# A change to a kernel

A Trainium2 kernel in raw Bass. Each change is traced through the code before it is run; then its result is given, and at the end why.

## The inputs

From the reference program:

~~~python
D_MODEL = 1024
BATCH = 1
SEQ = 256
DEPTH = 2
CTX_LEN = 256
GRID_W = 64
MLA_HEADS = 4
QK_NOPE = 64
QK_ROPE = 32
V_DIM = 64
Q_LORA = 256
KV_LORA = 128
ATTN_W = MLA_HEADS * V_DIM
Q_BLOCK = 128
ROPE_BASE = 10000.0
AXIS_DIM = QK_ROPE // 2
AXIS_FREQS = AXIS_DIM // 2
CONV_W = 256
CONV_K = 31
FOURIER_W = 256
FOURIER_GROUPS = 4
FOURIER_GDIM = FOURIER_W // FOURIER_GROUPS
SGU_W = 256
SGU_GROUPS = 4
SGU_GDIM = SGU_W // SGU_GROUPS
CHUNK = 128
MIX_W = ATTN_W + CONV_W + FOURIER_W + SGU_W
Q_OFF = 0
KV_OFF = Q_OFF + Q_LORA
ROPE_OFF = KV_OFF + KV_LORA
CONV_OFF = ROPE_OFF + QK_ROPE
FOUR_OFF = CONV_OFF + 2 * CONV_W
SGU_OFF = FOUR_OFF + FOURIER_W
GATE_OFF = SGU_OFF + 2 * SGU_W
IN_DIM = GATE_OFF + MIX_W
RMS_EPS = 1e-6
LN_EPS = 1e-5
N_MIX_HEADS = 16
HEAD_DIM = D_MODEL // N_MIX_HEADS
N_HEADS_DIL = 6
DILATED_PAIRS = ((128, 1), (512, 4), (2048, 16))
N_HEADS_DIFF = 4
DIFF_QK_DIM = HEAD_DIM // 2
N_HEADS_SB = 6
D_IN = sum(IN_SIZES)
D_FF = 2816
NORM_EPS = 1e-6
def setup_inputs(seed=0):
    out = dict(first_inputs(seed))
    for name, value in second_inputs(seed + 1).items():
        if name != "x":
            out[name + "_2"] = value
    return out
def setup_inputs(seed=0):
    import zlib
    import numpy as np
    out = dict(_drawn_inputs(seed))
    spreads = {}
    factors = {'ctx': 4.5,
     'b_ada': 3.865,
     'norm_g': 5.325,
     'q_norm_g': 8.0,
     'kv_norm_g': 8.0,
     'conv_b': 8.0,
     'conv_ln_g': 8.0,
     'conv_ln_b': 35.131,
     'b_pw': 25.939,
     'b_fourier': 23.341,
     'sgu_ln_g': 8.0,
     'sgu_ln_b': 8.0,
     'diff_subln_gain_2': 14.577}
    for name, (base, spread) in spreads.items():
        noise = np.random.default_rng([zlib.crc32(name.encode()), seed]).standard_normal(out[name].shape)
        drawn = base * np.exp(spread * noise) if base else spread * noise
        out[name] = __import__('jax').numpy.asarray(drawn.astype(out[name].dtype))
    for name, factor in factors.items():
        out[name] = (out[name] * factor).astype(out[name].dtype)
    return out
~~~

## The kernel

This version passes the check below. Parts that the changes do not touch are left out, as marked.

~~~python
from contextlib import ExitStack
import numpy as np
import concourse.bass as bass
from concourse import mybir
F32 = mybir.dt.float32
F32R = mybir.dt.float32r
ACT = mybir.ActivationFunctionType
ALU = mybir.AluOpType
AXX = mybir.AxisListType.X
P = 128
D = 1024
KD = D // P
T = 256
TT = 512
# ... lines 15 to 17 left out
NOPE = 64
ROPE = 32
QK = NOPE + ROPE
# ... lines 21 to 24 left out
FG_DIM = 64
# ... lines 26 to 50 left out
    def done(self, stage, *key):
        s = self.sem(stage)
        self.counts[stage] = self.counts.get(stage, 0) + 1
        self.table[(stage,) + key] = self.counts[stage]
        return s, 1
    def at(self, stage, *key):
        return self.sem(stage), self.table.get((stage,) + key, 1)
def constants():
# ... lines 59 to 61 left out
    ident = np.eye(P, dtype=f)
# ... lines 63 to 66 left out
    scale = 1.0 / np.sqrt(T * FG_DIM)
# ... lines 68 to 88 left out
    out["k_base"] = np.concatenate([ident, ones, heads2, ntri, -ones, pick, add4, swap4, full, gap, dft_d, dft_n, rope], 1).astype(f)
# ... lines 90 to 106 left out
def projection_banks():
    out = []
    for L in range(2):
        names = [(n, j) for n in "agq" for j in range(2)] + [("kv",), ("kr",)]
        names += [(n, j) for n in "fu" for j in range(2)]
        names += [("v", t) for t in range(4 if L == 0 else 2)] + [("gate", j) for j in range(8)]
        out.append({(n if len(n) > 1 else n[0]): (i + (0 if L else 1)) % 4 for i, n in enumerate(names)})
    return out
PB = projection_banks()
ADA_START = [(0, s) for s in (0, 4, 2, 6)]
ADA_LATER = [(0, 8), (0, 10)] + [(1, s) for s in range(0, 8, 2)]
ADA_NEXT = [(1, 8), (1, 10)]
ADA_PAIRS = ADA_START + ADA_LATER + ADA_NEXT
# ... lines 120 to 126 stand in the diff
             ((10, 12), "qk", (7, 9)), ((13, 14), "v", (3, 4)), ((15, 18), "qk", (10, 13)), ((16, 19), "qk", (11, 14)), ((17, 20), "qk", (12, 15)), ((21, 22), "v", (5, 6))]
PROJ2, PB2 = [], {}
for s, (_, kind, blocks) in enumerate(MIX_SLOTS):
    if kind == "qk":
        PROJ2 += [(2 * s + q, kind, (b,), (0, 1)) for q, b in enumerate(blocks)]
# ... lines 132 to 139 left out
def program(nc, I, out, table):
    ctx = ExitStack()
    with ctx:
# ... lines 143 to 145 left out
        done, at = M.done, M.at
# ... lines 147 to 151 left out
        X = sb("residual", [P, 2, D])
        KB = sb("const_base", [P, C_FIRST])
        vec = sb("vectors", [P, 3, P])
        vT = sb("vectors_T", [P, 3, P])
        ada = sb("ada", [P, 2, 24, 2])
        adag = sb("ada_gain", [P, KD, 2])
        stat = sb("stat", [P, 64])
        eps = sb("eps", [P, 4])
        gain_row = sb("gain_row", [P, D])
        ytmp = sb("scaled_out", [P, 2, 512])
# ... lines 162 to 171 left out
        hT, hL = twins("hT", [P, KD, TT], "hT_low", [P, KD, TT], first)
# ... lines 173 to 175 left out
        GB = gate_row[:, :, :]
# ... lines 177 to 234 left out
        ident, ones = KB[:, C_ID:C_ID + P], KB[:, C_ONES:C_ONES + P]
# ... lines 236 to 242 left out
        B = [ctx.enter_context(nc.psum_tensor(f"bank{i}", [P, 512], F32)) for i in range(8)]
# ... lines 244 to 247 left out
        def XN(t):
            return xn_blocks[:, (t + 1) % 4, :]
        def x_half(L, t, hf):
            return at("x_added", L, t, hf) if (t, hf) in ADDED[L] else at("x_updated", "b1", L, t, hf)
        def xt(t):
            return X[:, t, :] if t < 2 else XC[:, t - 2, :]
# ... lines 254 to 258 left out
        def add(name, items):
# ... lines 260 to 270 left out
        for L in range(2):
# ... lines 272 to 307 left out
        for L in range(2):
# ... lines 309 to 357 left out
        def _(sp):
# ... lines 359 to 372 left out
            sp.dma_start(KB[:, 0:P], I["k_base"][:, 0:P]).then_inc(M.sem("vec_loaded"), 16)
            sp.dma_start(KB[:, C_PICK:C_FULL], I["k_base"][:, C_PICK:C_FULL]).then_inc(M.sem("vec_loaded"), 16)
            n_first = base[("ffn", 0)]
            for n in range(n_first):
                fill(n, *SLOTS[n])
                if n == WIN[0, 0]:
                    sp.dma_start(KB[:, P:C_PICK], I["k_base"][:, P:C_PICK]).then_inc(M.sem("ones_loaded"), 16)
# ... lines 380 to 401 left out
            for t in range(2):
                for hf in range(2):
                    sp.wait_ge(*at("x_new", 5, t, hf))
                    cut = slice(hf * 512, (hf + 1) * 512)
                    sp.dma_start(out[0].rearrange("(t p) d -> t p d", p=P)[t][:, cut], X[:, t, cut]).then_inc(M.sem("stored"), 16)
# ... lines 407 to 409 left out
        def _(pool):
# ... lines 411 to 431 left out
            def layer(L):
# ... lines 433 to 440 left out
                for t in range(nq // P):
# ... lines 442 to 444 left out
                    pool.tensor_tensor(VN[:, t, :], VN[:, t, :], sgu_row[:, 1, :], ALU.add).then_inc(*done("v_affine", "ready", L, t))
# ... lines 446 to 459 left out
                for t in range(nq // P):
                    for n in range(2):
                        if (t, n) in ADDED[L]:
                            continue
                        pool.wait_ge(*at("out_scaled", "b1", L, t, n))
                        x = xt(t)[:, n * 512:(n + 1) * 512]
                        pool.tensor_tensor(x, x, ytmp[:, n, :], ALU.add).then_inc(*done("x_updated", "b1", L, t, n))
# ... lines 467 to 489 left out
        def _(act):
            A = act.activation
            for t in range(2):
                act.dma_start(X[:, t, :], I["x"][0].rearrange("(t p) d -> t p d", p=P)[t]).then_inc(M.sem("x_loaded"), 16)
# ... lines 494 to 512 left out
            def gate_copy(L, v, hf):
                act.wait_ge(*at("gate_rows", L, v, hf))
                A(GB[:, v, hf * 512:(hf + 1) * 512], B[GATE_BANK[L][v, hf]][:, :], ACT.Copy).then_inc(*done("gate_row_ready", L, v, hf))
            def norm(site, tiles):
                for t in tiles:
                    if site == ("b1", 0):
                        A(XN(t), xt(t), ACT.Square, accum_out=stat[:, t:t + 1]).then_inc(*done("sum_squares", *site, t))
                        act.wait_ge(*at("sum_squares", *site, t))
                        A(stat[:, 8 + t:9 + t], stat[:, t:t + 1], ACT.Sqrt, bias=eps[:, 0:1], scale=1.0 / D).then_inc(*done("rms_ready", *site, t))
                        continue
                    for hf in range(2):
                        act.wait_ge(*x_half(0, t, hf))
                        A(krot, xt(t)[:, hf * 512:(hf + 1) * 512], ACT.Square, accum_out=stat[:, 2 * t + hf:2 * t + hf + 1]).then_inc(*done("sum_squares", *site, t, hf))
                        act.wait_ge(*at("sum_squares", *site, t, hf))
                        if hf == 0:
# ... lines 528 to 541 stand in the diff
                        split_high(1)
                    act.wait_ge(*at("x_T", "b1", L, c))
                    act.wait_ge(*at("ada_ready", L, c // 4))
                    A(hT[:, c, 0:T], B[XB[L][c]][:, 0:T], ACT.Identity, scale=adag[:, c, 0:1], bias=ada[:, L, c, 0:1])
                    A(hT[:, c, T:TT], B[XB[L][c]][:, T:TT], ACT.Identity, scale=adag[:, c, 1:2], bias=ada[:, L, c, 1:2]).then_inc(*done("hT_ready_act", "b1", L, c))
                    if L == 0:
                        act.wait_ge(*at("hT_ready_act", "b1", 0, c))
                        A(hH[:, c, :], hT[:, c, :], ACT.Copy).then_inc(*done("first_high", "input", c))
                        act.wait_ge(*at("hT_ready_dve", "b1", 0, c + 1))
                        A(hH[:, c + 1, :], hT[:, c + 1, :], ACT.Copy).then_inc(*done("first_high", "input", c + 1))
# ... lines 552 to 554 left out
                for j in range(2):
                    act.wait_ge(*at("proj", L, "a", j))
                    if L:
                        act.wait_ge(*at("conv_tap", L - 1, j, CONV_K - 1))
                    else:
                        act.wait_ge(*at("set_up"))
                    src = B[PB[L]["a", j]][:, 0:nq].rearrange("p (s n) -> p s n", n=T)
# ... lines 562 to 567 stand in the diff
                    if L == 0 and j == 0:
                        split_high(6)
                if L:
                    ada_copy(*ADA_NEXT[0])
# ... lines 572 to 577 left out
                act.wait_ge(*at("proj", L, "kv"))
                A(kvp, B[PB[L]["kv"]][:, :], ACT.Copy)
                A(sq[:, 2, :], B[PB[L]["kv"]][:, :], ACT.Square).then_inc(*done("kv_part_ready", L))
# ... lines 581 to 589 left out
                A(rq[:, 0, 0:nq], B[4][:, 0:nq], ACT.Sqrt, bias=eps[:, 2:3], scale=float(QK) / 256).then_inc(*done("q_root", L))
                act.wait_ge(*at("kv_square_sum", L))
                A(rq[:, 1, :], B[5][:, :], ACT.Sqrt, bias=eps[:, 0:1], scale=1.0 / 128).then_inc(*done("kv_root", L))
# ... lines 593 to 621 left out
                A(stat[:, 40:40 + nq // P], stat[:, 33:33 + 2 * (nq // P):2], ACT.Sqrt, bias=eps[:, 1:2]).then_inc(*done("v_root", L))
                act.wait_ge(*at("conv_var", L))
                act.wait_ge(*at("q_latent", L, 1))
                A(rq[:, 0, 0:nq], B[5][:, 0:nq], ACT.Sqrt, bias=eps[:, 1:2], scale=1.0 / 256).then_inc(*done("conv_root", L))
                gate_silu(3)
                gate_silu(4)
                for q in range(2):
                    act.wait_ge(*at("conv_normalised", L, q))
                    A(csg[:, q, 0:nq], cacc[:, q, 0:nq], ACT.Silu, scale=vT[:, L, R_CLG + q:R_CLG + q + 1], bias=vT[:, L, R_CLB + q:R_CLB + q + 1]).then_inc(*done("conv_act", L, q))
# ... lines 631 to 650 left out
                def weights(i):
                    seg, h, par = UNITS[i] + (i % 2,)
                    keys = TT if seg == 0 else T
                    for qt in range(2):
                        act.wait_ge(*at("neg_max", L, seg, h, qt))
                        A(Pm[par][:, qt, 0:keys], B[qt][:, 0:keys], ACT.Exp, bias=stat[:, 16 + 2 * par + qt:17 + 2 * par + qt], accum_out=stat[:, 20 + 2 * par + qt:21 + 2 * par + qt]).then_inc(*done("exp_ready", L, seg, h, qt))
# ... lines 657 to 676 left out
                if L == 0:
                    for v, hf in ((0, 1), (1, 0), (1, 1)):
                        gate_copy(0, v, hf)
                    split_high(23)
                    branch_high(0)
# ... lines 682 to 687 stand in the diff
                    act.wait_ge(s_used, step(U - SPLIT + 1, j, 6))
                A(unit_in(WH, U), unit_source(U), ACT.Copy).then_inc(s_high, 1)
            layer(0)
            layer(1)
            A(stat[:, 60:61], eps[:, 0:1], ACT.Sqrt)
# ... lines 693 to 695 left out
            for t in range(2):
                for hf in range(2):
                    cut = slice(hf * 512, (hf + 1) * 512)
                    act.wait_ge(*x_half(1, t, hf))
                    A(XN2[:, t, cut], X[:, t, cut], ACT.Square, accum_out=stat[:, 2 * t + hf:2 * t + hf + 1]).then_inc(*done("final_squares", t, hf))
                    if hf == 0:
                        act.wait_ge(*at("final_squares", t, 0))
                        A(stat[:, 28 + t:29 + t], stat[:, 2 * t:2 * t + 1], ACT.Identity, bias=eps[:, 0:1], scale=1.0 / D).then_inc(*done("final_squares", t, "scaled"))
                act.wait_ge(*at("final_squares", t, 1))
                A(stat[:, 8 + t:9 + t], stat[:, 2 * t + 1:2 * t + 2], ACT.Sqrt, bias=stat[:, 28 + t:29 + t], scale=1.0 / D).then_inc(*done("final_root", t))
            def x_square(i, t, hf):
                act.wait_ge(*(at("x_new", i - 1, t, hf) if i else at("final_scaled", t, hf)))
                A(XN2[:, t, hf * 512:(hf + 1) * 512], X[:, t, hf * 512:(hf + 1) * 512], ACT.Square, accum_out=stat[:, 2 * t + hf:2 * t + hf + 1]).then_inc(*done("sum_squares", "site", i, t, hf))
            def site_norm(i):
                for hf in range(2):
                    x_square(i, 0, hf)
                for c in range(KD):
                    act.wait_ge(*at("x_T", "site", i, c if c < 4 else 4 + c % 2))
# ... lines 714 to 716 left out
                    A(HH[:, c, :], B[X_BANK[c]][:, half * T:(half + 1) * T], ACT.Copy, scale=vT[:, 2, R_PRE + 8 * i + c:R_PRE + 8 * i + c + 1]).then_inc(*done("input_high", i, c))
# ... lines 718 to 720 left out
                A(stat[:, 8:10], stat[:, 6:8], ACT.Sqrt).then_inc(*done("rms_ready", "site", i))
# ... lines 722 to 727 left out
            def site_tail(i):
                for t in range(2):
# ... lines 730 to 732 left out
                    for hf in range(2):
                        act.wait_ge(*y_out(i, t, hf))
                        A(unread, B[4 + 2 * t + hf][:, :], ACT.Square, accum_out=stat[:, 32 + 2 * t + hf:33 + 2 * t + hf]).then_inc(*done("y_squares", i, t, hf))
                        if hf == 0:
                            act.wait_ge(*at("y_squares", i, t, 0))
                            A(stat[:, 36 + t:37 + t], stat[:, 32 + 2 * t:33 + 2 * t], ACT.Identity, bias=e, scale=by).then_inc(*done("y_squares", i, t, "scaled"))
                    act.wait_ge(*at("y_squares", i, t, 1))
                    A(stat[:, 38 + t:39 + t], stat[:, 33 + 2 * t:34 + 2 * t], ACT.Sqrt, bias=stat[:, 36 + t:37 + t], scale=by).then_inc(*done("y_root", i, t))
# ... lines 741 to 791 left out
            def mix(i, n):
# ... lines 793 to 809 left out
                def fractions(*heads):
# ... lines 811 to 813 left out
                    for h in heads:
                        act.wait_ge(*at("z_part", "abs", n, h))
                        A(ZE[:, h, :], ZE[:, h, :], ACT.Exp, scale=-1.0).then_inc(*done("z_part", "exp", n, h))
# ... lines 817 to 845 left out
                for h in range(N_SB):
                    act.wait_ge(*at("z_part", "exp", n, h))
                    A(ZE[:, h, :], ZE[:, h, :], ACT.Ln, bias=1.0).then_inc(*done("z_part", "ln", n, h))
                projected(22, 24)
                act.wait_ge(*at("ob_part", "copied", n))
                A(unread, unread, ACT.Sqrt, bias=eps[:, 0:1]).then_inc(*done("ob_part", "root", n))
# ... lines 852 to 857 left out
                A(stat[:, 60:61], eps[:, 0:1], ACT.Sqrt)
                for U in range(u0 + 32, u0 + 32 + EARLY):
                    high(U)
            for i, (kind, n) in enumerate(SITES):
# ... lines 862 to 869 left out
        def _(dve):
            TS, STT, TTn, CP = dve.tensor_scalar, dve.scalar_tensor_tensor, dve.tensor_tensor, dve.tensor_copy
            dve.wait_ge(*at("vec_transposed"))
            CP(vT[:, :, :], B[0][:, 0:384].rearrange("p (b n) -> p b n", b=3)).then_inc(*done("vec_T", 0))
            def scale_rows(site, tiles):
                for t in tiles:
                    dve.wait_ge(*at("rms_ready", *site, t))
# ... lines 877 to 883 stand in the diff
                TTn(ada[:, m, b0:b1, :], B[7][:, c:c + 2 * (b1 - b0)].rearrange("p (b v) -> p b v", v=2), vT[:, m, b0:b1].unsqueeze(2).to_broadcast([P, b1 - b0, 2]), ALU.add).then_inc(*done(stage, m))
            def modulation(L, half):
                ab, lo = "p (a b) v -> p a b v", 4 * half
                if L == 0:
                    dve.wait_ge(*at("ada_T", *ADA_START[1 + 2 * half]))
                elif half == 0:
# ... lines 890 to 892 left out
                bias = vT[:, L, 0:16].rearrange("p (a b) -> p a b", a=2)[:, :, lo:lo + 4].unsqueeze(3).to_broadcast([P, 2, 4, 2])
                TTn(ada[:, L, 0:16, :].rearrange(ab, a=2)[:, :, lo:lo + 4, :], rows, bias, ALU.add).then_inc(*done("ada_biased", L, half))
                dve.wait_ge(*at("ada_biased", L, half))
                STT(adag[:, lo:lo + 4, :], ada[:, L, 8 + lo:12 + lo, :], 1.0, vT[:, L, R_NORM + lo:R_NORM + lo + 4].unsqueeze(2).to_broadcast([P, 4, 2]), ALU.add, ALU.mult).then_inc(*done("ada_ready", L, half))
            def split_low(u):
                dve.wait_ge(*at("first_high", "weight", u))
                TTn(first_low(u), first_raw(u), first_high(u).bitcast(F32), ALU.subtract).then_inc(*done("first_low", "weight", u))
# ... lines 900 to 912 stand in the diff
                    dve.wait_ge(*at("ada_ready", L, c // 4))
                    dve.wait_ge(*at("x_T", "b1", L, c))
                    TS(hT[:, c, 0:T], B[XB[L][c]][:, 0:T], adag[:, c, 0:1], ada[:, L, c, 0:1], ALU.mult, ALU.add)
                    TS(hT[:, c, T:TT], B[XB[L][c]][:, T:TT], adag[:, c, 1:2], ada[:, L, c, 1:2], ALU.mult, ALU.add).then_inc(*done("hT_ready_dve", "b1", L, c))
                    if L == 0 and c == 5:
                        split_low(1)
                    if L == 0:
                        for q in (c - 1, c):
                            dve.wait_ge(*at("first_high", "input", q))
                            dve.wait_ge(*at("hT_ready_act" if q % 2 == 0 else "hT_ready_dve", "b1", 0, q))
                            TTn(hL[:, q, :], hT[:, q, :], hH[:, q, :].bitcast(F32), ALU.subtract).then_inc(*done("first_low", "input", q))
# ... lines 924 to 940 left out
                TTn(krot[NOPE:QK, 0:T], B[6][NOPE:QK, 0:T], rcos, ALU.mult).then_inc(*done("key_rope", "cos", L))
                CP(krot[NOPE:QK, T:TT], B[6][NOPE:QK, T:TT]).then_inc(*done("key_rope", "copied", L))
                TTn(ropet[NOPE:QK, 0:T], B[7][NOPE:QK, 0:T], rsin, ALU.mult).then_inc(*done("key_rope", "sin", L))
                dve.wait_ge(*at("key_rope", "cos", L))
                dve.wait_ge(*at("key_rope", "sin", L))
                TTn(krot[NOPE:QK, 0:T], krot[NOPE:QK, 0:T], ropet[NOPE:QK, 0:T], ALU.add).then_inc(*done("key_rope", "ready", L))
# ... lines 947 to 968 left out
                for j in range(2):
                    dve.wait_ge(*at("conv_tap", L, j, CONV_K - 1))
                    STT(cacc[:, j, 0:nq], B[4][:, 0:nq], -1.0 / 256, cacc[:, j, 0:nq], ALU.mult, ALU.add).then_inc(*done("conv_centred", L, j))
# ... lines 972 to 980 left out
                dve.reciprocal(rq[:, 1, :], rq[:, 1, :]).then_inc(*done("inverse", "kv", L))
                dve.wait_ge(*at("inverse", "kv", L))
# ... lines 983 to 986 left out
                for t in range(nt):
                    dve.wait_ge(*at("v_copied", L, t))
                    TS(VN[:, t, :], VN[:, t, :], stat[:, 32 + 2 * t:33 + 2 * t], stat[:, 40 + t:41 + t], ALU.subtract, ALU.mult).then_inc(*done("v_normalised", L, t))
# ... lines 990 to 997 left out
                for j in range(2):
                    dve.wait_ge(*at("conv_square", L, j))
                    TTn(cacc[:, j, 0:nq], cacc[:, j, 0:nq], rq[:, 0, 0:nq], ALU.mult).then_inc(*done("conv_normalised", L, j))
# ... lines 1001 to 1003 left out
                for m in range(2):
                    dve.wait_ge(*at("fourier_out", L, m))
                    dve.wait_ge(*at("sg_ready", L, 4 + m))
                    STT(SG[:, 4 + m, 0:nq], B[4 + m][:, 0:nq], vT[:, L, R_BF + m:R_BF + m + 1], SG[:, 4 + m, 0:nq], ALU.add, ALU.mult).then_inc(*done("four_branch", L, m))
                for m in range(2):
                    dve.wait_ge(*at("conv_out", L, m))
                    STT(SG[:, 2 + m, 0:nq], B[6 + m][:, 0:nq], vT[:, L, R_BPW + m:R_BPW + m + 1], SG[:, 2 + m, 0:nq], ALU.add, ALU.mult).then_inc(*done("conv_branch", L, m))
                for m in range(2):
                    dve.wait_ge(*at("sgu_mixed", L, m))
                    dve.wait_ge(*at("u_gated", L, m))
                    TTn(SG[:, 6 + m, 0:nq], B[4 + m][:, 0:nq], U[:, m, 0:nq], ALU.mult).then_inc(*done("sgu_branch", L, m))
                for j in range(2):
# ... lines 1016 to 1018 left out
                    part = ropet[NOPE:QK, :].rearrange("p (h n) -> p h n", h=2)
                    TTn(qn, qc, rcos.unsqueeze(1).to_broadcast([ROPE, 2, T]), ALU.mult).then_inc(*done("query_rope", "cos", L, j))
# ... lines 1021 to 1023 left out
                    TTn(part, B[j][NOPE:QK, :].rearrange("p (h n) -> p h n", h=2), rsin.unsqueeze(1).to_broadcast([ROPE, 2, T]), ALU.mult).then_inc(*done("query_rope", "sin", L, j))
                    dve.wait_ge(*at("query_rope", "sin", L, j))
                    dve.wait_ge(*at("query_rope", "cos", L, j))
                    TTn(qn, qn, part, ALU.add).then_inc(*done("query_rope", "ready", L, j))
# ... lines 1028 to 1036 left out
                def row_scale(i):
# ... lines 1038 to 1043 left out
                    for qt in range(2):
                        TS(Pm[par][:, qt, 0:keys], Pm[par][:, qt, 0:keys], stat[:, 24 + 2 * par + qt:25 + 2 * par + qt], None, ALU.mult).then_inc(*done("p_ready", L, seg, h, qt))
                def gated_heads(p):
# ... lines 1047 to 1050 left out
                    TTn(sl, src, sl, ALU.mult).then_inc(*done("attn_ready", L, seg, j))
# ... lines 1052 to 1071 left out
                    for u in range(24, 30):
                        split_low(u)
                if L:
                    for unit in range(EARLY):
# ... lines 1076 to 1096 stand in the diff
                    for j in range(2):
                        accv = cacc[:, j, 0:nseg * T].rearrange("p (s n) -> p s n", n=T)
                        src = CG[:, j, 0:nseg, k:k + T]
                        w = vT[:, L, R_CW + 2 * k + j:R_CW + 2 * k + j + 1]
                        if k == 0:
                            dve.wait_ge(*at("glu_ready", L, j))
                            TS(accv, src, w, vT[:, L, R_CB + j:R_CB + j + 1], ALU.mult, ALU.add).then_inc(*done("conv_tap", L, j, k))
                        else:
                            dve.wait_ge(*at("conv_tap", L, j, k - 1))
                            STT(accv, src, w, accv, ALU.mult, ALU.add).then_inc(*done("conv_tap", L, j, k))
                    yield
            def low(U, j=None):
                dve.wait_ge(s_high, step(U + 1, j, 6))
                TTn(unit_in(WL, U), unit_source(U), unit_in(WH, U).bitcast(F32), ALU.subtract).then_inc(s_low, 1)
# ... lines 1111 to 1113 left out
            for t in range(2):
# ... lines 1115 to 1117 left out
                for hf in range(2):
                    cut = slice(hf * 512, (hf + 1) * 512)
                    STT(X[:, t, cut], X[:, t, cut], stat[:, 12 + t:13 + t], gain_row[:, cut], ALU.mult, ALU.mult).then_inc(*done("final_scaled", t, hf))
            def lambda_sums():
                dve.wait_ge(M.sem("base_loaded"), 64)
                for m in range(2):
                    for q in range(2):
                        last = dve.tensor_tensor_reduce(out=S2[:, m, q * 32:q * 32 + 32], in0=lam_in[:, m, q * 64:q * 64 + 32], in1=lam_in[:, m, q * 64 + 32:q * 64 + 64], scale=1.0, scalar=0.0, op0=ALU.mult, op1=ALU.add, accum_out=lamv[:, m, q:q + 1])
                    last.then_inc(*done("lambda_part", "sums", m))
            def lambdas():
                for m in range(2):
# ... lines 1129 to 1131 left out
                    TS(lamv[:, m, 5:6], vT[:, 2, R_SUB + m:R_SUB + m + 1], 1.0 - init, None, ALU.mult).then_inc(*done("lambda_part", "gain", m))
# ... lines 1133 to 1137 left out
            def inverse(i):
# ... lines 1139 to 1141 left out
                TTn(stat[:, 6:8], stat[:, 0:4:2], stat[:, 1:4:2], ALU.add).then_inc(*done("x_mean", "sum", i))
                dve.wait_ge(*at("x_mean", "sum", i))
                TS(stat[:, 6:8], stat[:, 6:8], 1.0 / D, eps[:, 0:1], ALU.mult, ALU.add).then_inc(*done("x_mean", "ready", i))
                if SITES[i][0] == "ffn":
                    dve.wait_ge(*at("x_mean", "ready", i))
                    TS(stat[:, 10:12], stat[:, 6:8], 4 * RMS_EPS, None, ALU.mult).then_inc(*done("eps_scaled", i))
# ... lines 1148 to 1153 left out
            def site_tail(i):
                def gained(t, hf):
# ... lines 1156 to 1158 left out
                    TTn(XN2[:, t, cut], B[4 + 2 * t + hf][:, :], gain_row[:, cut], ALU.mult).then_inc(*done("y_gained", i, t, hf))
                def update(t):
# ... lines 1161 to 1164 left out
                    for hf in range(2):
                        cut = slice(hf * 512, (hf + 1) * 512)
                        dve.wait_ge(*at("y_gained", i, t, hf))
                        STT(X[:, t, cut], XN2[:, t, cut], sc, X[:, t, cut], ALU.mult, ALU.add).then_inc(*done("x_new", i, t, hf))
# ... lines 1169 to 1172 left out
            def ffn(i, n):
# ... lines 1174 to 1177 left out
                def gate_scaled(par, ready, j=None):
                    dve.wait_ge(s_added, step(ready - n, j, 2))
                    TTn(gsum[:, par, :], gsum[:, par, :], norm_row, ALU.mult).then_inc(s_gate, 1)
# ... lines 1181 to 1186 left out
                def multiplied(par, ready, j=None):
                    dve.wait_ge(s_up, step(ready - n, j, 2))
                    dve.wait_ge(s_silu, step(ready, j, 2))
                    TTn(hbuf[:, par, :], hbuf[:, par, :], sgate[:, par, :], ALU.mult).then_inc(s_h, 1)
# ... lines 1191 to 1193 left out
                def hidden_low(par, ready, to=None):
                    to = par if to is None else to
                    dve.wait_ge(s_hh, ready)
                    TTn(HBL[:, to, :], hbuf[:, par, :], HBH[:, to, :].bitcast(F32), ALU.subtract).then_inc(s_hl, 1)
# ... lines 1198 to 1239 left out
                TTn(gsum[:, 1, :], B[2][:, 0:T], norm_row, ALU.mult).then_inc(s_gate, 1)
# ... lines 1241 to 1243 left out
                TTn(hbuf[:, 1, :], B[3][:, 0:T], sgate[:, 1, :], ALU.mult).then_inc(s_h, 1)
# ... lines 1245 to 1247 left out
            def mix(i, n):
# ... lines 1249 to 1297 left out
                def softplus(h):
                    dve.wait_ge(*at("z_part", "ln", n, h))
                    if h < 4:
                        STT(ZP[:, h, :], B[Z_BANK[h]][:, 0:384], 0.0, ZE[:, h, :], ALU.max, ALU.add).then_inc(*done("softplus_ready", n, h))
                    else:
                        dve.wait_ge(*at("z_positive", n, h))
                        TTn(ZP[:, h, :], ZP[:, h, :], ZE[:, h, :], ALU.add).then_inc(*done("softplus_ready", n, h))
                def log_weight(h):
                    dve.wait_ge(*at("z_less_sum", n, h))
                    STT(ZE[:, h, :], B[h % 4][:, 0:384], 0.0, gap, ALU.min, ALU.add).then_inc(*done("log_weight", n, h))
# ... lines 1308 to 1384 left out
                for h in (4, 5):
                    dve.wait_ge(*at("z_part", "abs", n, h))
                    TS(ZP[:, h, :], B[Z_BANK[h]][:, 0:384], 0.0, None, ALU.max).then_inc(*done("z_positive", n, h))
# ... lines 1388 to 1420 left out
        def _(pe):
            mm, tr = pe.matmul, pe.transpose
            readers = {b: [] for b in range(8)}
            def hand_over(b, *reads):
                old, readers[b] = readers[b], list(reads)
                return old
# ... lines 1427 to 1457 left out
            def three(o, lhs, rhs, start, stop):
                for m, (x, y) in enumerate(((0, 0), (0, 1), (1, 0))):
                    last = mm(o, lhs(x), rhs(y), start=start and m == 0, stop=stop and m == 2, skip_group_check=True)
                return last
            def gate_rows(L, v, hf):
                pe.wait_ge(*at("gates_biased", L))
                for r in hand_over(GATE_BANK[L][v, hf], ("gate_row_ready", L, v, hf)):
                    pe.wait_ge(*at(*r))
                for c in range(4):
                    last = mm(B[GATE_BANK[L][v, hf]][:, c * P:(c + 1) * P], ada[:, L, 16 + 4 * hf + c, v:v + 1].to_broadcast([P, P]), ident, start=True, stop=True)
                last.then_inc(*done("gate_rows", L, v, hf))
            def layer(L):
                nq = TT if L == 0 else T
                nt = nq // P
                def x_transposes(cs):
                    for c in cs:
                        for r in hand_over(XB[L][c], ("hT_ready_act" if c % 2 == 0 else "hT_ready_dve", "b1", L, c)):
                            pe.wait_ge(*at(*r))
                    for t in range(4):
                        pe.wait_ge(*at("x_scaled", "b1", L, t))
                        for c in cs:
# ... lines 1479 to 1487 stand in the diff
                        pe.wait_ge(*at(*r))
                    for g in range(4):
                        last = tr(B[5][:, g * P:(g + 1) * P], w_s[:, g, :], ident)
                    last.then_inc(*done("ws_transposed", L))
                if L == 0:
                    ada_products(*ADA_START[0])
                    ada_half(*ADA_START[1], 0)
                    x_transposes([0, 1])
                    ada_half(*ADA_START[1], 1)
                    ada_transposes(*ADA_START[0])
                    x_transposes([2, 3])
                    ada_transposes(*ADA_START[1])
                    ada_half(*ADA_START[2], 0)
                    x_transposes([4])
# ... lines 1502 to 1504 left out
                    x_transposes([5])
                    ada_half(*ADA_START[3], 1)
                    x_transposes([7])
                    ada_transposes(*ADA_START[3])
                    x_transposes([6])
                    for r in hand_over(2):
# ... lines 1511 to 1518 stand in the diff
                    bank = PB[0][name if j is None else key]
                    for r in hand_over(bank, reader):
                        pe.wait_ge(*at(*r))
                    pe.wait_ge(*at("first_low", "weight", u))
                    w = (first_high(u), first_low(u))
                    for k in range(KD):
                        last = three(B[bank][:, :], lambda x: w[x][:, k, :], lambda y: hs[y][:, k, :], k == 0, k == KD - 1)
                    last.then_inc(*done("proj", 0, *key))
                def first_two():
# ... lines 1528 to 1531 left out
                    for k, j in [(k, j) for ks in (range(0, 4), range(4, 6), range(6, 8)) for j in range(2) for k in ks]:
# ... lines 1533 to 1536 left out
                        last = three(B[PB[0]["a", j]][:, :], lambda x: w[j][x][:, k, :], lambda y: hs[y][:, k, :], k == 0, k == KD - 1)
                        if k == KD - 1:
                            last.then_inc(*done("proj", 0, "a", j))
                def project(name, j, n, lhs, out_rows, ncol, reader, first=False):
                    if L == 0:
                        project_split(name, j, {"g": 2, "q": 4, "kv": 6, "f": 8, "u": 10, "gate": 14}[name] + (j or 0), reader)
                        return
                    key = (name,) if j is None else (name, j)
                    bank = PB[L][name if j is None else key]
                    for r in hand_over(bank, reader):
                        pe.wait_ge(*at(*r))
# ... lines 1548 to 1554 stand in the diff
                def col(n, w, a, m):
                    return lambda k: cols(n, w)[:, k, a:a + m]
                allp = slice(0, P)
                def sq_sums():
# ... lines 1559 to 1569 left out
                def key_rope(n):
# ... lines 1571 to 1573 left out
                    if L == 0:
                        for m in range(2):
                            for k in range(KD):
                                last = mm(b[32 * (k % 4):32 * (k % 4) + 32, :], cols(n, 160)[:, k, P:P + ROPE], hs[m][:, k, :].bitcast(F32), start=(m == 0 and k < 4), stop=(m == 1 and k >= 4), skip_group_check=True)
                    else:
                        for k in range(KD):
                            last = mm(b[32 * (k % 4):32 * (k % 4) + 32, :], cols(n, 160)[:, k, P:P + ROPE], hT[:, k, :], start=(k < 4), stop=(k >= 4), skip_group_check=True)
# ... lines 1581 to 1610 left out
                for name, s, rd in (("a", 0, "a_ready"), ("g", 1, "conv_gate_ready"), ("q", 2, "q_part_ready")):
                    n = WIN[L, s]
                    pe.wait_ge(*filled(n))
                    if L == 0 and s == 0:
                        first_two()
# ... lines 1616 to 1621 stand in the diff
                pe.wait_ge(*filled(n))
                project("kv", None, n, col(n, 160, 0, P), allp, TT, ("kv_part_ready", L))
                key_rope(n)
                if L:
# ... lines 1626 to 1641 left out
                for t in range(nt):
# ... lines 1643 to 1645 left out
                    if L == 0:
                        pe.wait_ge(*at("first_low", "weight", 13))
                        w = (FH[:, 0:2, :].rearrange("p u (k n) -> p k u n", k=KD), ring_low[:, n % RING, :].rearrange("p (k u n) -> p k u n", k=KD, u=2))
                        o = b[:, 0:256].rearrange("p (u n) -> p u n", u=2)
                    for k in range(KD):
                        if L == 0:
                            last = three(o, lambda x: hs[x][:, k, t * P:(t + 1) * P], lambda y: w[y][:, k], k == 0, k == KD - 1)
# ... lines 1653 to 1758 left out
                def transposes(i, qt):
                    seg, h = UNITS[i]
                    bank = 2 + qt if L == 0 else 2
# ... lines 1762 to 1767 left out
                def weighted(p):
                    seg, j = UNITS[2 * p][0], UNITS[2 * p][1] // 2
                    k0, nk = (0, 4) if seg == 0 else (2, 2)
                    bank, c = (4 + j, 0) if L == 0 else (3, j * T)
# ... lines 1772 to 1847 left out
            def site_norm(i):
                def warm(count):
                    for _ in range(count):
                        mm(B[0][:, :], ident, KB[:, 0:512], start=True, stop=True)
# ... lines 1852 to 2136 left out
    for L in range(2):
# ... lines 2138 to 2148 left out
        I = {n: nc.dram_tensor("in_" + n, v.shape, _mybir.dt.from_np(v.dtype), kind="ExternalInput").ap() for n, v in arrays.items()}
# ... lines 2150 to 2157 left out
~~~

## The check

Each version is built for the chip and then run in the instruction-level simulator with its race detector on. The run must end, and the outputs must be finite and agree with the reference within bounds. A version can fail by a data race, a semaphore race, a deadlock, NaN or inf, wrong values, a read of memory that it has not written, or a refusal by the build. The simulator fills memory that was never written with NaN and refuses most reads of bytes that still belong to an earlier tile.

## Change 1, to the kernel above

~~~diff
--- before.py
+++ after.py
@@ -120,7 +120,8 @@
 ADA_BANK = {pair: 5 + i % 2 if pair in ADA_START else 6 for i, pair in enumerate(ADA_PAIRS)}
 ADA_ROW = {pair: i % 2 for i, pair in enumerate(ADA_PAIRS)}
 XB = ((1, 2, 0, 3, 4, 3, 5, 0), (0, 1, 2, 3, 4, 5, 6, 7))
-ADDED = [{(2, 1), (3, 1)}, {(1, 1)}]
+ADDED = [{(0, 1), (1, 1)}, {(1, 1)}]
+XT2 = [[((0, 2), 0), ((1, 3), 1), ((4, 6), 2), ((5, 7), 3)], [((0, 2), 4), ((1, 3), 5), ((4, 6), 7), ((5, 7), 5)]]
 GATE_BANK = [{(0, 0): 6, (0, 1): 7, (1, 0): 6, (1, 1): 7}, {(0, 0): 6, (0, 1): 7}]
 YB = [{(t, h): 2 * t + h for t in range(4) for h in range(2)}, {(t, h): 4 + 2 * t + h for t in range(2) for h in range(2)}]
 MIX_SLOTS = [((2, 3), "qk", (2, 3)), ((0, 1), "qk", (0, 1)), ((4, 5), "qk", (4, 5)), ((6, 7), "v", (0, 1)), ((9, 11), "qk", (6, 8)), ((8, 23), "v", (2, 7)),
@@ -528,14 +529,25 @@
                             A(stat[:, 28 + t:29 + t], stat[:, 2 * t:2 * t + 1], ACT.Identity, bias=eps[:, 0:1], scale=1.0 / D).then_inc(*done("sum_squares", *site, t, "scaled"))
                     act.wait_ge(*at("sum_squares", *site, t, "scaled"))
                     A(stat[:, 8 + t:9 + t], stat[:, 2 * t + 1:2 * t + 2], ACT.Sqrt, bias=stat[:, 28 + t:29 + t], scale=1.0 / D).then_inc(*done("rms_ready", *site, t))
+            def second_input(part, pairs):
+                for q in pairs:
+                    chunks, bank = XT2[part][q]
+                    act.wait_ge(*at("x_T", "b1", 1, part, q))
+                    act.wait_ge(*at("ada_ready", 1, 1))
+                    for n, c in enumerate(chunks):
+                        A(hT[:, c, part * T:(part + 1) * T], B[bank][:, n * T:(n + 1) * T], ACT.Identity, scale=adag[:, c, part:part + 1], bias=ada[:, 1, c, part:part + 1]).then_inc(*done("hT_ready_act", "b1", 1, part, c))
             def layer(L):
                 nq = TT if L == 0 else T
-                norm(("b1", L), range(4))
-                if L == 0:
+                if L == 0:
+                    norm(("b1", 0), range(4))
                     ada_copy(*ADA_START[0])
                     ada_copy(*ADA_START[1])
-                for c in range(0, KD, 2):
-                    if L == 0 and c == 4:
+                else:
+                    norm(("b1", 1), range(2))
+                    second_input(0, (0, 2))
+                    norm(("b1", 1), range(2, 4))
+                for c in range(0, KD, 2) if L == 0 else ():
+                    if c == 4:
                         ada_copy(*ADA_START[2])
                         ada_copy(*ADA_START[3])
                         split_high(0)
@@ -562,6 +574,8 @@
                     A(CG[:, j, 0:nq // T, PAD:PAD + T], src, ACT.Copy).then_inc(*done("a_ready", L, j))
                     if L == 0:
                         split_high(4 + j)
+                if L:
+                    second_input(1, (0, 2))
                 for j in range(2):
                     act.wait_ge(*at("proj", L, "g", j))
                     A(csg[:, j, 0:nq], B[PB[L]["g", j]][:, 0:nq], ACT.Sigmoid).then_inc(*done("conv_gate_ready", L, j))
@@ -682,6 +696,7 @@
                     branch_high(1)
                     for u in range(24, 30):
                         split_high(u)
+                    A(stat[:, 60:61], eps[:, 0:1], ACT.Sqrt)
             def high(U, j=None):
                 act.wait_ge(*at_slot(UNITS2[U][0], j))
                 if U >= SPLIT:
@@ -877,7 +892,7 @@
                     dve.reciprocal(stat[:, 12 + t:13 + t], stat[:, 8 + t:9 + t]).then_inc(*done("inverse", "rms", *site, t))
                     dve.wait_ge(*at("inverse", "rms", *site, t))
                     if site == ("b1", 1):
-                        dve.wait_ge(*at("y_ready", "b1", 0, 3 if t == 3 else 2, 1))
+                        dve.wait_ge(*(at("y_ready", "b1", 0, 3, 1) if t == 3 else at("wout_used", 0, 3, 0)))
                     TS(XN(t), xt(t), stat[:, 12 + t:13 + t], None, ALU.mult).then_inc(*done("x_scaled", *site, t))
             def biased(m, b0, b1, stage):
                 c = 64 * m + 2 * b0
@@ -900,13 +915,37 @@
             def branch_low(b):
                 dve.wait_ge(*at("first_high", "branch", b))
                 TTn(SGL[:, b, :], SG[:, b, :], SGH[:, b, :].bitcast(F32), ALU.subtract).then_inc(*done("first_low", "branch", b))
+            def out_scaled(L, t, hf):
+                dve.wait_ge(*at("y_ready", "b1", L, t, hf))
+                dve.wait_ge(*at("gate_row_ready", L, t // 2, hf))
+                if t:
+                    dve.wait_ge(*x_half(L, t - 1, hf))
+                elif L:
+                    dve.wait_ge(*x_half(0, 3, hf))
+                TTn(ytmp[:, hf, :], B[YB[L][t, hf]][:, :], GB[:, t // 2, hf * 512:(hf + 1) * 512], ALU.mult).then_inc(*done("out_scaled", "b1", L, t, hf))
+                if (t, hf) in ADDED[L]:
+                    x = xt(t)[:, hf * 512:(hf + 1) * 512]
+                    dve.wait_ge(*at("out_scaled", "b1", L, t, hf))
+                    TTn(x, x, ytmp[:, hf, :], ALU.add).then_inc(*done("x_added", L, t, hf))
+            def second_input(part, pairs):
+                for q in pairs:
+                    chunks, bank = XT2[part][q]
+                    dve.wait_ge(*at("x_T", "b1", 1, part, q))
+                    dve.wait_ge(*at("ada_ready", 1, 1))
+                    for n, c in enumerate(chunks):
+                        TS(hT[:, c, part * T:(part + 1) * T], B[bank][:, n * T:(n + 1) * T], adag[:, c, part:part + 1], ada[:, 1, c, part:part + 1], ALU.mult, ALU.add).then_inc(*done("hT_ready_dve", "b1", 1, part, c))
             def layer(L):
                 nq = TT if L == 0 else T
                 nt = nq // P
                 if L == 0:
                     scale_rows(("b1", 0), range(4))
                     modulation(0, 0)
-                for c in range(1, KD, 2):
+                else:
+                    second_input(0, (1, 3))
+                    out_scaled(0, 3, 1)
+                    scale_rows(("b1", 1), range(2, 4))
+                    second_input(1, (1, 3))
+                for c in range(1, KD, 2) if L == 0 else ():
                     if L == 0 and c == 5:
                         modulation(0, 1)
                         split_low(0)
@@ -1076,21 +1115,10 @@
                         low(unit)
                 for t in range(nt):
                     for hf in range(2):
-                        dve.wait_ge(*at("y_ready", "b1", L, t, hf))
-                        dve.wait_ge(*at("gate_row_ready", L, t // 2, hf))
-                        if t:
-                            dve.wait_ge(*x_half(L, t - 1, hf))
-                        elif L:
-                            dve.wait_ge(*x_half(0, 3, hf))
-                        TTn(ytmp[:, hf, :], B[YB[L][t, hf]][:, :], GB[:, t // 2, hf * 512:(hf + 1) * 512], ALU.mult).then_inc(*done("out_scaled", "b1", L, t, hf))
-                        if (t, hf) in ADDED[L]:
-                            x = xt(t)[:, hf * 512:(hf + 1) * 512]
-                            dve.wait_ge(*at("out_scaled", "b1", L, t, hf))
-                            TTn(x, x, ytmp[:, hf, :], ALU.add).then_inc(*done("x_added", L, t, hf))
-                    if L == 0 and t == 2:
-                        scale_rows(("b1", 1), range(1))
-                if L == 0:
-                    scale_rows(("b1", 1), range(1, 4))
+                        if (L, t, hf) != (0, 3, 1):
+                            out_scaled(L, t, hf)
+                        if L == 0 and (t, hf) in ((1, 1), (2, 0)):
+                            scale_rows(("b1", 1), [hf ^ 1])
             def conv_steps(L):
                 nseg = 2 if L == 0 else 1
                 for k in range(CONV_K):
@@ -1479,9 +1507,22 @@
                             last = tr(B[XB[L][c]][:, t * P:(t + 1) * P], XN(t)[:, c * P:(c + 1) * P], ident)
                             if t == 3:
                                 last.then_inc(*done("x_T", "b1", L, c))
+                def second_transposes(part, pairs):
+                    for q in pairs:
+                        chunks, bank = XT2[part][q]
+                        for r in hand_over(bank, ("hT_ready_act" if q % 2 == 0 else "hT_ready_dve", "b1", 1, part, chunks[1])):
+                            pe.wait_ge(*at(*r))
+                    for t in range(2):
+                        pe.wait_ge(*at("x_scaled", "b1", 1, 2 * part + t))
+                        for q in pairs:
+                            chunks, bank = XT2[part][q]
+                            for n, c in enumerate(chunks):
+                                last = tr(B[bank][:, n * T + t * P:n * T + (t + 1) * P], XN(2 * part + t)[:, c * P:(c + 1) * P], ident)
+                            if t:
+                                last.then_inc(*done("x_T", "b1", 1, part, q))
                 def warm(count):
                     for _ in range(count):
-                        mm(B[2][:, :], ident, X[:, 0, 0:512], start=True, stop=True)
+                        mm(B[0 if L else 2][:, :], ident, KB[:, 0:512] if L else X[:, 0, 0:512], start=True, stop=True)
                 def spatial_transposes():
                     pe.wait_ge(M.sem("small_loaded"), SW * (L + 1))
                     for r in hand_over(5, ("wsT_ready", L)):
@@ -1511,8 +1552,10 @@
                         pe.wait_ge(*at(*r))
                     warm(2)
                 else:
-                    x_transposes(range(6))
-                    x_transposes(range(6, KD))
+                    for r in hand_over(0):
+                        pe.wait_ge(*at(*r))
+                    warm(2)
+                    second_transposes(0, range(4))
                 hs = (hH, hL)
                 def project_split(name, j, u, reader):
                     key = (name,) if j is None else (name, j)
@@ -1548,7 +1591,9 @@
                     b = B[bank]
                     for k in range(KD):
                         if first:
-                            pe.wait_ge(*at("hT_ready_act" if k % 2 == 0 else "hT_ready_dve", "b1", L, k))
+                            pe.wait_ge(*at("hT_ready_act" if k % 2 == 0 else "hT_ready_dve", "b1", 1, 0, k))
+                        if name == "kv":
+                            pe.wait_ge(*at("hT_ready_act" if k % 2 == 0 else "hT_ready_dve", "b1", 1, 1, k))
                         last = mm(b[out_rows, 0:ncol], lhs(k), hT[:, k, 0:ncol], start=(k == 0), stop=(k == KD - 1))
                     last.then_inc(*done("proj", L, *key))
                     return last
@@ -1616,6 +1661,8 @@
                         continue
                     for j in range(2):
                         project(name, j, n, col(n, 256, j * P, P), allp, nq, (rd, L, j), (name, j) == ("a", 0))
+                        if L and name == "g":
+                            second_transposes(1, (0, 1, 2) if j == 0 else (3,))
                     if L:
                         ada_half(*ADA_NEXT[s // 2], s % 2)
                 n = WIN[L, 3]
~~~

### Trace

1. The diff, hunk by hunk.
- Constants: `ADDED[0]` becomes `{(0,1),(1,1)}`. `XT2` gives pairs of chunks and banks: part 0 in banks 0–3, part 1 in 4, 5, 7, 5.
- ACT: `second_input` writes even chunks of `hT`, one half of the columns at a time. `norm` of layer 1 is split into tiles 0–1 and 2–3; the c loop is for layer 0 only.
- ACT: `second_input(1,(0,2))` goes between the "a" and "g" evacuations. A dummy Sqrt writes `stat[:,60:61]`.
- DVE `scale_rows`: tiles 0–2 wait for `wout_used(0,3,0)`.
- DVE: `out_scaled` and `second_input` become functions. `(0,3,1)` moves into layer 1; tiles 0 and 1 are scaled inside the layer 0 output loop.
- PE: `second_transposes`; `warm` uses `B[0]` and `KB` in layer 1; `project` has new waits; part 1 is transposed around the two "g" products.

2. `ADDED`. Pool skips (0,1) and (1,1), so its order is (0,0), (1,0), (2,0), (2,1), (3,0), (3,1). DVE adds the two skipped halves under `x_added`. `x_half` chooses by the same set, so every half has one writer and one semaphore. Does `ytmp` lose a guard? `out_scaled(0,1,1)` waits for `x_added(0,0,1)`, issued earlier on DVE; `out_scaled(0,2,1)` waits for `x_added(0,1,1)`; `out_scaled(0,3,1)` waits for Pool's (2,1). Layer 1's first trip, `out_scaled(1,0,1)`, waits for `x_half(0,3,1)`, now Pool's. Closed by `dve.wait_ge(*x_half(L, t - 1, hf))` and its `elif L` line.

3. DVE tail of layer 0. The trips are (0,0), (0,1), (1,0), (1,1), then `scale_rows([0])` since 1^1 = 0; then (2,0) and `scale_rows([1])` since 0^1 = 1; then (2,1), (3,0); (3,1) is skipped. Scaling tile 0 needs `rms_ready("b1",1,0)`, which needs `x_half(0,0,0)` from Pool and `x_half(0,0,1)` from DVE, both downstream of trips already issued. Tile 1 needs (1,0) and (1,1), also issued. ACT's layer 0 tail is gate copies and splits, as far as printed. No cycle there.

4. Can `wout_used(0,3,0)` hang DVE before it has read banks 4–7? `YB[0]` gives eight different banks, `2*t+h`, so output products need no `out_scaled` of the same layer. Banks 6 and 7 also carried gate rows, whose reader is ACT's `gate_copy`. The wait is thus on PE progress independent of the later DVE trips. Does it cover the last reader of `xn_blocks` 1–3? The `done("wout_used", ...)` line and the alias of `xn_blocks` are left out, and `at` falls back to 1 for an unknown key. This cannot be closed from the printed lines.

5. Part 0 on PE. `hand_over(0)` returns the reader `out_scaled(0,0,0)`; `warm(2)` then overwrites bank 0. It reads `KB[:,0:512]`, a legal F32 operand that `site_norm`'s `warm` also takes; SP loads `KB` during layer 0. `second_transposes(0, range(4))` hands over banks 0–3, whose remaining readers are `out_scaled` (0,1), (1,0), (1,1), all issued before `x_scaled` of tile 0. It waits for `x_scaled` 0 and 1. For q=1, chunks 1 and 3 go to bank 1: columns 0–127 and 256–383 for t=0, 128–255 and 384–511 for t=1. `x_T` is raised at t=1, after all four. Both readers take `n * T:(n + 1) * T`. Indices agree.

6. Order of counts. `done` counts per stage, so it is enough that each stage comes from one queue in one order. `x_T` is PE's: part 0 q=0..3, part 1 q=0,1,2, then 3. `hT_ready_act`, `hT_ready_dve`, `x_scaled` and `out_scaled` each stay on one engine. `out_scaled(0,3,1)` is traced after (0,3,0) and before layer 1's trips. No wait can be met by a different engine's increment.

7. The circle DVE–ACT–PE in layer 1. DVE: `second_input(0,(1,3))`, `out_scaled(0,3,1)`, tiles 2 and 3, `second_input(1,(1,3))`. The first needs only part 0 transposes and `ada_ready(1,1)`. The layer 1 `modulation` call is left out, but the old beginning of layer 1 shows no such call before its `ada_ready` waits, so it came earlier. Tile 3 needs `rms_ready` 3, which needs Pool's (3,1), which needs `out_scaled(0,3,1)`: that stands before `scale_rows(range(2, 4))`. ACT reaches `norm(range(2,4))` after its part 0 input. No cycle.

8. Part 1. PE issues a0, a1, an ada half, g0, then transposes q=0,1,2 to banks 4, 5, 7. Old readers are `out_scaled` (2,0), (2,1), (3,1), all issued on DVE before part 1's `x_scaled`. Bank 7's last read is guarded by `hand_over(7, ...)`. After g1, q=3 reuses bank 5: `hand_over` returns `hT_ready_dve(...,1,3)`, which DVE issues from q=1 before it waits for q=3. ACT's part 1 input follows the "a" copies and precedes the wait for g; g0 on PE needs none of ACT's later work. Free.

9. Projection banks. `PB[1]` is a0=1, a1=2, g0=3, g1=0, q0=1, q1=2, kv=3, kr=0. a0 hands over bank 1 from `hT_ready_dve(...,0,3)`, and g1 takes bank 0 from `hT_ready_act(...,0,2)`. The named chunk is the second of its pair, so both reads are behind it. None meets banks 4, 5, 7. The ada products use bank 6; its last reader `out_scaled(0,3,0)` precedes part 0's `hT_ready_dve`, which a0 has awaited.

10. Who reads `hT` columns 256–511? Layer 1's a, g and q take `ncol = nq = 256`, and v takes t=0,1, so part 0 is enough and a0 waits for all eight chunks. kv takes 512 columns and waits for part 1 chunk by chunk: `if name == "kv"`. `key_rope` follows kv on PE, so it is covered. ACT and DVE write the upper half while PE reads the lower: disjoint bytes.

11. `krot` as scratch. ACT's squares of tiles 2 and 3 now run later. DVE's layer 1 `krot` writes take the key-rope result, produced after PE awaited part 1, hence after ACT's norm. Closed by the kv wait. The `stat` cells are 0–7, 8–11, 28–31; the dummy Sqrt writes cell 60, whose other printed writers are on ACT.

12. Longer life of `XN(2)` and `XN(3)`, blocks 3 and 0. They are read until after g1, where previously all reads ended before a0. An alias written in that span would be corrupted; the allocation is left out. Likewise a hidden wait on the old key `("x_T","b1",1,c)` would fall to 1. The printed users of the old layer 1 keys, in `project` and the two input loops, are all changed.

13. PSUM bits. The transposes overwrite and no accumulation group is open in their banks: a and g sit in 0–3, ada in 6. The Trainium skill's PSUM page says a `first_mm` clears bits only in the bank it writes, so the ada group in bank 6 survives.

14. Weighing. No printed line gives a fault. The riskiest access is the `XN(0)` write behind `wout_used(0,3,0)`, closed only if that event follows the last read of its alias; a race there would be the likeliest failure. The riskiest printed access, bank 5 used twice, is closed by `hand_over(bank, ...)`. The forecast is a pass.

Verdict before the run: it passes the check (chance of passing: 77 in 100).

### Result

The version passed the check. It also gave the right result on a Trainium2 chip.

## Why change 1 passed

A near version failed with a data race:

~~~text
RaceCondition: Single-core race (core 0)
WRITE(residual) without proper synchronization with prior op READ(residual) which is PE instruction #1185, but this WRITE is only synchronized with PE instructions through #1163.
Prior Instruction I-6559 :  PE Matmult wait:S[out_scaled]>=1 out=[dt.float32@bank0_set:[[512, 128], [1, 512]]] in=[dt.float32@residual_set:[[2048, 128], [1, 512]], dt.float32@const_base_set:[[1480, 128], [1, 128]]] start_tensor_calc=True stop_tensor_calc=True tile_size=(128, 128) tile_position=(0, 0) 
[cut]
~~~

From that version to this one:

~~~diff
--- before.py
+++ after.py
@@ -1523,5 +1523,5 @@
                 def warm(count):
                     for _ in range(count):
-                        mm(B[2 if L == 0 else 0][:, :], ident, X[:, 0, 0:512], start=True, stop=True)
+                        mm(B[0 if L else 2][:, :], ident, KB[:, 0:512] if L else X[:, 0, 0:512], start=True, stop=True)
                 def spatial_transposes():
                     pe.wait_ge(M.sem("small_loaded"), SW * (L + 1))
@@ -1593,6 +1593,6 @@
                         if first:
                             pe.wait_ge(*at("hT_ready_act" if k % 2 == 0 else "hT_ready_dve", "b1", 1, 0, k))
-                        if name == "kv" and k in (6, 7):
-                            pe.wait_ge(*at("hT_ready_act" if k == 6 else "hT_ready_dve", "b1", 1, 1, k))
+                        if name == "kv":
+                            pe.wait_ge(*at("hT_ready_act" if k % 2 == 0 else "hT_ready_dve", "b1", 1, 1, k))
                         last = mm(b[out_rows, 0:ncol], lhs(k), hT[:, k, 0:ncol], start=(k == 0), stop=(k == KD - 1))
                     last.then_inc(*done("proj", L, *key))
~~~

The place that could most easily break is PE's filler product in layer 1. It is issued after `for r in hand_over(0):`, a wait met once `out_scaled(0, 0, 0)` is done. From then on Pool may run `pool.tensor_tensor(x, x, ytmp[:, n, :], ALU.add)` on the first half of residual tile 0, waiting only for `out_scaled`, not for PE.

The near version's `warm` read `X[:, 0, 0:512]`, exactly that half. Its message fits: a PE Matmult on `bank0`, `wait:S[out_scaled]>=1`, reading `residual`, not ordered before a WRITE(residual). The writer is not named; Pool's update of tile 0, half 0 is the likely one. `KB[:, 0:512] if L else X[:, 0, 0:512]` removes the pair, since the printed code writes `KB` only by load. The deciding rule comes from code and message: a read must be ordered before a later write of its bytes.

The second differing line matters too. With waits only at k of 6 and 7, the kv product would read chunk 5's upper columns at k = 5, and PE's printed waits do not order that read behind the write that follows `second_transposes(1, ... (3,))`. Not run as a failure; `if name == "kv":` now waits at every k.

The trace in hindsight. The forecast was right. Step 10 closes the kv read correctly through `if name == "kv"`. Step 5 accepts `warm` on legality and loading alone; it does not ask what the replaced operand `X` would have met, which is the near version's fault, and step 14 does not rank it. Steps 4, 7 and 12 rested on left-out lines (the `wout_used` event, the layer 1 `modulation` call, the alias of `xn_blocks`). The pass settles those doubts in the simulator; the chip result shows correct values in its run only.

To carry over. When filler products or input writes move to overlap the previous layer's output updates, check that each filler operand has no later unordered writer, and that each accumulation step comes after a wait, its own or an earlier one on its engine, that covers its chunk.
